# A change to a kernel

A Trainium2 kernel in raw Bass. Each change is traced through the code before it is run; then its result is given, and at the end why.

## The inputs

From the reference program:

~~~python
D_MODEL = 2048
BATCH = 1
SEQ = 256
DEPTH = 2
N_A_LAYERS = DEPTH // 2
N_B_LAYERS = DEPTH - N_A_LAYERS
S5_WIDTH = D_MODEL
S5_GROUP = 16
S5_GROUPS = S5_WIDTH // S5_GROUP
S5_STATE = 64
DT_MIN = 1e-3
DT_MAX = 1e-1
FOX_HEAD_DIM = 128
FOX_HEADS = D_MODEL // FOX_HEAD_DIM
FOX_WIDTH = FOX_HEADS * FOX_HEAD_DIM
Q_BLOCK = 128
RMS_EPS = 1e-6
NEG_INF = -1e30
F32 = jnp.float32
CHUNK = 64
EPS = 1e-6
NEG_INF_2 = -1e30
ROPE_BASE = 10000.0
RET_HEADS = 8
RET_DK = 128
RET_DV = 256
RET_QK_W = RET_HEADS * RET_DK
RET_V_W = RET_HEADS * RET_DV
MLA_HEADS = 16
MLA_Q_RANK = 512
MLA_KV_RANK = 512
MLA_NOPE = 128
MLA_ROPE = 64
MLA_DV = 128
MLA_V_W = MLA_HEADS * MLA_DV
N_BRANCH = 2
IN_SPLITS = (RET_QK_W, RET_QK_W, RET_V_W, RET_V_W, MLA_Q_RANK, MLA_KV_RANK, MLA_ROPE, MLA_V_W, N_BRANCH * D_MODEL)
D_IN = 2 * RET_QK_W + 2 * RET_V_W + MLA_Q_RANK + MLA_KV_RANK + MLA_ROPE + MLA_V_W + N_BRANCH * D_MODEL
_drawn_inputs = setup_inputs
def setup_inputs(seed=0):
    out = dict(first_inputs(seed))
    for name, value in second_inputs(seed + 1).items():
        if name != "x":
            out[name + "_2"] = value
    return out
def setup_inputs(seed=0):
    import zlib
    import numpy as np
    out = dict(_drawn_inputs(seed))
    spreads = {}
    factors = {'s5_a_re': 8.0,
     's5_b_glu': 8.0,
     'kv_norm': 3.648,
     'b_mod_2': 8.0,
     'g_norm_2': 8.0,
     'g_cq_2': 8.0,
     'g_ckv_2': 8.0,
     'w_uq_2': 5.787,
     'g_final_2': 2.82}
    for name, (base, spread) in spreads.items():
        noise = np.random.default_rng([zlib.crc32(name.encode()), seed]).standard_normal(out[name].shape)
        drawn = base * np.exp(spread * noise) if base else spread * noise
        out[name] = __import__('jax').numpy.asarray(drawn.astype(out[name].dtype))
    for name, factor in factors.items():
        out[name] = (out[name] * factor).astype(out[name].dtype)
    return out
~~~

## The kernel

This version passes the check below. Parts that the changes do not touch are left out, as marked.

~~~python
from contextlib import ExitStack
import math
import numpy as np
import concourse.bass as bass
from concourse import mybir
F32 = mybir.dt.float32
F32R = mybir.dt.float32r
I32 = mybir.dt.int32
ALU = mybir.AluOpType
ACT = mybir.ActivationFunctionType
AXX = mybir.AxisListType.X
P = 128
T = 256
D = 2048
KT = D // P
EPS = 1e-6
# ... lines 17 to 22 left out
FOX_H, MLA_H, RET_H = 16, 16, 8
FOX_SCALE = 128 ** -0.5
# ... lines 25 to 52 left out
JOBS, NBLOCKS = plan()
# ... lines 54 to 73 left out
SPLITS = [("pre0", 4), ("gelu", 4), ("s5gated", 4), ("kv", 4), ("pre1", 4), ("foxgated", 4)] + \
# ... lines 75 to 84 left out
SPLIT_BEFORE = running(SPLITS)
STAGED_BEFORE = running([(n, g) for n, g in SPLITS if n[:-1] not in ("mlagated", "retgated") and n not in ("gelu", "foxgated")])
NSQUARES = {n: k for n, k, _ in NORMS}
TILE_NORMS = [n for n, k, _ in NORMS if k == KT]
COLUMN_NORMS = [n for n, _, f in NORMS if f == D]
# ... lines 90 to 95 stand in the diff
    return j - FOX_FIRST - 1 if job == "q" else KT - FOX_FIRST - 1 + j
ROPE_L = 8 + 1 + 2 * MLA_G
def hybrid_program(nc, x_t, x_p, wstream, modstream, vecs, s5_adt, s5_b, s5_c, s5_cbd, s5_skip, fox_bf, positions,
                   eye, rope_inv, masks, decay, out):
    K = 1024
    BASE, TOP = 16512, 229344
    with ExitStack() as ctx:
# ... lines 103 to 117 left out
        xs = at("xs", [P, KT, 2, T], F32R, o_xs)
# ... lines 119 to 123 left out
        w1, w2, w3 = (at(f"w{i + 1}", [P, KT, T], F32, o_w[i]) for i in range(3))
        stg = at("stg", [P, 2, 4, T], F32, o_stg)
        ident = at("ident", [P, P], F32, take(512))
        part = at("part", [P, P], F32, take(512))
# ... lines 128 to 134 left out
        rstd = at("rstd", [P, T], F32, take(K))
        ms = at("ms", [P, 2], F32, take(32))
# ... lines 137 to 183 left out
        acc = [ctx.enter_context(nc.psum_tensor(f"acc{i}", [P, 512], F32)) for i in range(2)]
        bank = [ctx.enter_context(nc.psum_tensor(f"bank{i}", [P, 512], F32)) for i in range(6)]
# ... lines 186 to 188 left out
        def sem(name):
            if name not in sems:
                sems[name] = ctx.enter_context(nc.semaphore(name))
            return sems[name]
# ... lines 193 to 200 left out
        x_loaded = [sem(f"x_loaded{g}") for g in range(4)]
        cbd_loaded = sem("cbd_loaded")
        b_loaded = [sem(f"b_loaded{i}") for i in range(2)]
        def bcast(ap2, n):
            return ap2.rearrange("p (a m) -> p a m", a=1).to_broadcast([ap2.shape[0], n, ap2.shape[1]])
# ... lines 206 to 211 left out
        def group(buf):
            return lambda g: buf[:, 4 * g:4 * g + 4, :]
        def vcol(name):
            return lambda i: vec[:, VEC_AT[name] + i:VEC_AT[name] + i + 1]
        def stg_half(g):
            return stg[:, g % 2, :, :]
# ... lines 218 to 223 left out
            def link(ins):
                n[0] += 1
                ins.then_inc(s, 1)
                eng.wait_ge(s, n[0])
            return link
        def blocks_of(eng, key, block, side=None, fresh=False):
# ... lines 230 to 258 left out
        def before_last(side, early, last=KT - 1):
# ... lines 260 to 265 left out
        def split_ahead(key, j):
            b0, _, nb, _ = JOBS[key]
            return not isinstance(j, int) or b0 + j + SPL < NBLOCKS
        def pieces(key, j):
            b0, _, nb, per = JOBS[key]
            if per == 1 or per == "values":
                return None, True
            return (b0 + j - 1 + SPL, per[j]), key[1][:3] == "ukv" and j == nb - 1
# ... lines 274 to 286 stand in the diff
                return head_tile(g, 6 + jt)
            return head_tile(g, jt) if jt < 6 else head_tile(g + 1, jt - 2)
        def values_read(key, j):
            return 12 * VALUE_JOBS.index(key) + 3 * (j // 4) + j % 4 + 1
        def value_half(key, jt, src, h):
            o, q = divmod(jt, 2)
# ... lines 293 to 322 left out
            return range(kept[0], kept[1])
        engines = ctx.enter_context(ExitStack())
        block = engines.enter_context(nc.Block())
# ... lines 326 to 336 stand in the diff
            for i in range(2):
                sp.dma_start(s5braw[i][:, :, :, :], s5_b[:, :, group_pairs(i), :]).then_inc(b_loaded[i], 16)
            sp.dma_start(cbd[:, :, :, :], s5_cbd[0]).then_inc(cbd_loaded, 16)
            for n in range(2, RAW):
                sp.dma_start(raw[n][:, :], wstream[n]).then_inc(raw_loaded[n], 16)
            whole = NBLOCKS // RAW
            with sp.Fori(1, whole) as i:
                for s in range(RAW):
                    sp.wait_ge(w_lo_done, i * RAW + (s - RAW + 1))
                    sp.dma_start(raw[s][:, :], wstream[bass.ds(i * RAW + s, 1), :, :].rearrange("a p n -> (a p) n")
                                 ).then_inc(raw_loaded[s], 16)
            for n in range(whole * RAW, NBLOCKS):
                sp.wait_ge(w_lo_done, n - RAW + 1)
                sp.dma_start(raw[n % RAW][:, :], wstream[n]).then_inc(raw_loaded[n % RAW], 16)
            for g in range(4):
                sp.wait_ge(sem("result_ready"), g + 1)
                sp.dma_start(group(out)(g), group(w1)(g)).then_inc(sem("result_stored"), 16)
            sp.wait_ge(sem("result_stored"), 64)
        @block.gpsimd
# ... lines 356 to 362 stand in the diff
                    pool.wait_ge(sem("s5_w0"), g)
                    pool.dma_start(s5braw[(g + 1) % 2][:, :, :, :], s5_b[:, :, group_pairs(g + 1), :]
                                   ).then_inc(sem(f"b_again{g - 1}"), 16)
# ... lines 366 to 383 left out
        def _(act):
            link = linked(act, "act_step")
            def split_hi(n, s):
                slot = s % RAW
                act.wait_ge(raw_loaded[slot], n * 4 + (16 - 4 * slot))
                act.activation(whi[s % SPL][:, :], raw[slot][:, :], ACT.Copy).then_inc(w_hi_done, 1)
# ... lines 390 to 395 left out
            def project(key, side=None, held=False):
                b0 = JOBS[key][0]
                def one(j, s):
                    piece, whole = pieces(key, j)
                    if key in VALUE_JOBS and j % 4 < 3:
                        act.wait_ge(sem("values_read"), values_read(key, j))
# ... lines 402 to 407 stand in the diff
                                act.wait_ge(acc_summed, t)
                            act.activation(one_half_tile(key, jt), acc[par % 2][:, 0:T], ACT.Copy).then_inc(acc_summed, 1)
                            continue
                        if is_value(key, jt):
                            to, half = value_half(key, jt, acc[par % 2], 1)
                            act.activation(to, half, ACT.Copy).then_inc(acc_low_copied, 1)
                            continue
# ... lines 415 to 417 left out
                        if positive(j, t - 1):
                            act.wait_ge(acc_summed, t - 1)
                        act.activation(acctmp[:, par % 2, :], acc[par % 2][:, T:2 * T], ACT.Copy,
                                       scale=FOX_SCALE if key == (None, "q") else 1.0).then_inc(acc_low_copied, 1)
# ... lines 422 to 424 left out
            def z_copy(j, t):
# ... lines 426 to 429 left out
                act.activation(tile(w2, j), acc[t % 2][:, 0:T], ACT.Copy).then_inc(acc_summed, 1)
# ... lines 431 to 433 left out
            def square_tile(name, buf, ready, n0, weight=None):
                def side(j):
                    act.wait_ge(ready, n0 + j + 1)
                    if j >= 8:
                        act.wait_ge(sq_used, SQ_BEFORE[name] + j - 7)
                    act.activation(stg_tiles[:, j % 8, :], buf[:, j, :], ACT.Square).then_inc(sq_done, 1)
                    if name == "final":
                        act.activation(w1[:, j, :], h[:, j, :], ACT.Copy, scale=vcol("g_final")(j)).then_inc(sem("final_weighted"), 1)
                    if weight:
                        act.wait_ge(sq_done, SQ_BEFORE[name] + j + 1)
                        act.activation(buf[:, j, :], buf[:, j, :], ACT.Copy, scale=vcol(weight)(j)).then_inc(sem("post_weighted"), 1)
                return side
            def squares(name, src, staging):
                for g in range(NSQUARES[name]):
                    if g >= 2:
                        act.wait_ge(sq_used, SQ_BEFORE[name] + g - 1)
                    act.activation(staging(g), src(g), ACT.Square).then_inc(sq_done, 1)
            def modulate(name, mv):
                for g in range(4):
                    act.wait_ge(sem("norm_scaled"), 4 * (name == "pre_l1") + g + 1)
                    for k in range(4):
                        i = 4 * g + k
                        last = act.activation(stg_half(g)[:, k, :], stg_half(g)[:, k, :], ACT.Identity, scale=gsc[:, i:i + 1],
                                              bias=mv[:, i:i + 1])
                    last.then_inc(x_staged, 1)
                    split_x(name, stg_half, xs, JOBS[(0 if name == "pre_l0" else 1, "rq")][1], (g,))
            def root(name):
                act.wait_ge(ms_ready, NORM_NO[name] + 1)
                of = ms if name in COLUMN_NORMS else rstd
                act.activation(of[:, :], of[:, :], ACT.Sqrt).then_inc(ms_rooted, 1)
            def split_x(name, src, dst, tiles, groups=None, key=None):
                if tiles:
                    act.wait_ge(acc_done, tiles)
                for g in groups or range(SPLIT_GROUPS[name]):
                    if key:
                        act.wait_ge(sem("x_released"), released(key, g))
                    if name in STAGED_BEFORE:
                        act.wait_ge(x_staged, STAGED_BEFORE[name] + g + 1)
                    act.activation(dst[:, 4 * g:4 * g + 4, 0, :], src(g), ACT.Copy).then_inc(x_hi_done, 1)
            def swap_halves(x, swapped):
                act.activation(swapped[0:64], x[64:P], ACT.Copy, scale=-1.0)
                act.activation(swapped[64:P], x[0:64], ACT.Copy).then_inc(rope_swapped, 1)
# ... lines 476 to 479 left out
            def attend_slot(a0, k, heads):
                if k + 1 < heads:
                    i, a = k + 1, a0 + k + 1
                    act.wait_ge(sem("att_max"), a + 1)
                    for n, (lo, hi) in enumerate(((0, 128), (128, 384))):
                        last = act.activation(smx[:, i % 2, lo:hi], smx[:, i % 2, lo:hi], ACT.Exp,
                                              bias=stat[:, i % 2, 2 + n:3 + n], accum_out=stat[:, i % 2, 4 + n:5 + n])
                    last.then_inc(sem("att_exp"), 1)
                if 0 <= k - 1 < heads:
# ... lines 489 to 492 left out
                    act.activation(ptx[:, i % 2, :], bank[2][:, 0:384], ACT.Copy).then_inc(sem("att_copied"), 1)
            act.wait_ge(sem("adt_loaded"), 16)
# ... lines 495 to 516 stand in the diff
                    act.wait_ge(sem("v_ready"), 3)
                for j in range(4):
                    act.activation(state[:, :, :, 0:NCH - 1].rearrange("p r (q k j) c -> p q j k r c", q=SG, j=4)[:, g, j, :, :, :],
                                   bank[j][:, :].rearrange("p (k r c) -> p k r c", k=4, r=2)[:, :, :, 0:NCH - 1], ACT.Copy
# ... lines 521 to 527 left out
            def take_b(g, i):
# ... lines 529 to 531 left out
                for m in range(2):
                    last = act.activation(bt[:, d, r, :, 64 * m:64 * m + 64], src[:, :, 64 * m:64 * m + 64], ACT.Copy,
                                          scale=half_mask(m))
                last.then_inc(sem("bt_ready"), 1)
            def take_k(g):
                act.wait_ge(sem("k_done"), 4 * (g + 1))
                src = bank[2][:, :].rearrange("p (d k c) -> p d k c", d=CH, k=4)
                for m in range(2):
                    c = slice(GC * m, GC * m + GC)
                    last = act.activation(kc[:, g, :, :, c], src[:, :, :, c], ACT.Copy, scale=half_mask(m))
                last.then_inc(sem("k_copied"), 1)
            def spread_k(g):
# ... lines 544 to 548 left out
                for j in range(4):
                    rows = slice(32 * j, 32 * j + 32)
                    last = act.activation(k128[rows, :, :, rows], kc[rows, g, :, :, :], ACT.Copy)
                last.then_inc(sem("k_spread"), 1)
            def keep_states(b):
                n = min(4, NCH - 2 - 4 * b)
                act.wait_ge(sem("s5_scanned"), 4 * (4 * b + n))
                act.activation(state[:, :, :, 4 * b + 1:4 * b + 1 + n],
                               ring[:, 4 * (b % 3):4 * (b % 3) + n, :, :].rearrange("p n r m -> p r m n"), ACT.Copy
                               ).then_inc(sem("states_kept"), 1)
            def u_side(j):
                g, i = divmod(j, 4)
                if i == 0 and g:
                    take_e(g - 1)
                take_b(g, 2 * i)
# ... lines 564 to 569 stand in the diff
                    take_e(SG - 1)
                if 1 <= j <= SG:
                    take_y(j - 1)
# ... lines 573 to 576 left out
                if j == 8:
                    act.activation(cact[:, :], vec[:, VEC_AT["c"]:VEC_AT["c"] + KT], ACT.Sigmoid).then_inc(sem("c_sigmoid"), 1)
# ... lines 579 to 583 left out
            def take_yc(g):
# ... lines 585 to 587 left out
                for m in range(2):
                    last = act.activation(ycs[g][:, 0:2, :, :, m, :].rearrange("p t s j c -> p (t s j) c"),
                                          ybank[g % 2][0][:, :].rearrange("p (n c) -> p n c", c=GC), ACT.Copy, scale=row_mask(m))
                last.then_inc(sem("yc_first"), 1)
# ... lines 592 to 594 left out
            def gelu_hi(g):
                act.wait_ge(sem("gelu_done"), g + 1)
                act.activation(xs[:, 4 * g:4 * g + 4, 0, :], group(w1)(g), ACT.Copy).then_inc(x_hi_done, 1)
            act.wait_ge(acc_done, 32)
# ... lines 599 to 612 left out
            def glu_gate(g, tiles=range(4)):
                act.wait_ge(acc_summed, JOBS[(None, "glu")][1] + 4 * g + tiles[-1] + 1)
                for i in tiles:
                    ins = act.activation(w3[:, 4 * g + i, :], w3[:, 4 * g + i, :], ACT.Sigmoid, bias=vcol("b_glu")(4 * g + i))
                    if i == 2:
                        ins.then_inc(sem("glu_most"), 1)
# ... lines 619 to 629 stand in the diff
                glu_gate(3, range(3))
            project((None, "glu"), side=before_last(glu_side, gated_early), held=True)
            glu_gate(3, (3,))
            split_held((None, "glu"))
            split_x("s5gated", group(w1), xs, JOBS[(None, "s5out")][1], (3,))
            project((None, "s5out"), side=square_tile("post0", w3, acc_summed, JOBS[(None, "s5out")][1], "norm_post0"), held=True)
            split_held((None, "s5out"))
            root("post0")
            for g in range(4):
                if g >= 2:
                    act.wait_ge(sq_used, SQ_BEFORE["mid"] + g - 1)
                act.wait_ge(sem("residual"), g + 1)
                act.activation(stg_half(g), group(h)(g), ACT.Square).then_inc(sq_done, 1)
# ... lines 643 to 645 left out
            act.wait_ge(x_lo_done, SPLIT_BEFORE["kv"] + 4)
# ... lines 647 to 658 left out
            def forget(j):
                if j == 0:
                    act.wait_ge(sem("forget_in"), 1)
                    link(act.activation(fcum[0:FOX_H, 1, :], fcum[0:FOX_H, 0, :], ACT.Abs))
                    act.activation(fcum[0:FOX_H, 1, :], fcum[0:FOX_H, 1, :], ACT.Exp, scale=-1.0).then_inc(sem("forget_exp"), 1)
# ... lines 664 to 669 left out
            def z_gate(g, tiles=range(4), turn=0):
                first = 4 * g + tiles[0]
                act.wait_ge(acc_summed, JOBS[(None, "foxz")][1] + 4 * g + tiles[-1] + 1)
# ... lines 673 to 681 left out
            def fox_hi(groups, key):
                for g in groups:
# ... lines 684 to 686 left out
                    act.activation(xs[:, 4 * g:4 * g + 4, 0, :], group(w3)(g), ACT.Copy).then_inc(x_hi_done, 1)
# ... lines 688 to 698 left out
            for l in range(2):
# ... lines 700 to 805 left out
                def back_side(j):
# ... lines 807 to 816 left out
                    if 6 <= j < 10:
                        act.activation(group(w3)(j - 6), group(w3)(j - 6), ACT.Sigmoid).then_inc(sem("gb_gate"), 1)
# ... lines 819 to 826 left out
                project((l, "out"), side=square_tile(nxt, h, sem("h_updated"), KT * l), held=True)
# ... lines 828 to 831 left out
        def _(dve):
# ... lines 833 to 849 left out
            def mod_step(mod, j, s):
                dve.wait_ge(mod_loaded[s % 2], j * 8 + (8 * (mod * MOD_STEPS - s % 2) + 16))
                scale = cact[:, bass.ds(j, 1)] if not isinstance(j, int) else cact[:, j:j + 1]
                if isinstance(j, int) and j == 0:
                    if mod:
                        dve.wait_ge(mod_reduced, 4 * mod)
                    dve.tensor_scalar(modacc[:, :], modw[s % 2][:, :], scale, None, ALU.mult).then_inc(mod_acc, 1)
                    return
                dve.wait_ge(mod_acc, j + MOD_STEPS * mod)
                dve.scalar_tensor_tensor(out=modacc[:, :], in0=modw[s % 2][:, :], scalar=scale, in1=modacc[:, :],
                                         op0=ALU.mult, op1=ALU.add).then_inc(mod_acc, 1)
# ... lines 861 to 864 left out
            def project(key, dest, rows=P, side=None, turn=lambda ap: ap, held=False):
# ... lines 866 to 870 left out
                def one(j, s):
                    if mod is not None:
                        for step in mod_steps_beside(key, j):
                            mod_step(mod, step, s if not isinstance(step, int) else step)
                    piece, whole = pieces(key, j)
                    for t, par, jt, q in tiles_of(key, j, s):
                        if piece:
                            lo_piece(*piece, q)
# ... lines 879 to 884 stand in the diff
                        if is_value(key, jt):
                            to, half = value_half(key, jt, acc[par % 2], 0)
                            dve.tensor_copy(to, half).then_inc(acc_summed, 1)
                            continue
                        if key == (None, "q"):
                            dve.scalar_tensor_tensor(out=dest(jt), in0=acc[par % 2][:, 0:T], scalar=FOX_SCALE,
                                                     in1=acctmp[:, par % 2, :], op0=ALU.mult, op1=ALU.add).then_inc(acc_summed, 1)
                        else:
                            dve.tensor_tensor(out=dest(jt), in0=turn(acc[par % 2][0:rows, 0:T]),
                                              in1=turn(acctmp[0:rows, par % 2, :]), op=ALU.add).then_inc(acc_summed, 1)
# ... lines 895 to 897 left out
                if mod is not None:
# ... lines 899 to 901 left out
                    dve.tensor_tensor(out=modv[l][:, 8 * c:8 * c + 8], in0=bank[3][:, 0:8], in1=vec[:, b:b + 8],
                                      op=ALU.add).then_inc(mod_added, 1)
# ... lines 904 to 907 left out
            def sum_squares(name, j):
                dve.wait_ge(sq_done, SQ_BEFORE[name] + j + 1)
                if j == 0:
                    return
                if j == 1:
                    tt(rstd[:, :], stg_tiles[:, 0, :], stg_tiles[:, 1, :], ALU.add).then_inc(sq_used, 2)
                    return
                dve.wait_ge(sq_used, SQ_BEFORE[name] + j)
                tt(rstd[:, :], rstd[:, :], stg_tiles[:, j % 8, :], ALU.add).then_inc(sq_used, 1)
# ... lines 917 to 925 left out
            def rms(name):
                if name in TILE_NORMS:
                    dve.wait_ge(sem("tiles_summed"), TILE_NORMS.index(name) + 1)
                else:
                    dve.wait_ge(sq_used, SQ_BEFORE[name] + NSQUARES[name])
                of, n = (ms, 2) if name in COLUMN_NORMS else (rstd, T)
                dve.tensor_scalar(of[:, :], bank[0][:, 0:n], 256 / OVER[name], EPS, ALU.mult, ALU.add).then_inc(ms_ready, 1)
                dve.wait_ge(ms_rooted, NORM_NO[name] + 1)
                dve.reciprocal(of[:, :], of[:, :]).then_inc(rstd_ready, 1)
                if name in COLUMN_NORMS:
                    dve.wait_ge(sem("rstd_spread"), COLUMN_NORMS.index(name) + 1)
                    link(dve.tensor_copy(rstd[:, :], bank[4][:, 0:T]))
                else:
                    dve.wait_ge(rstd_ready, NORM_NO[name] + 1)
            def split_x(name, src, dst, g):
                dve.wait_ge(x_hi_done, SPLIT_BEFORE[name] + g + 1)
                dve.tensor_tensor(out=dst[:, 4 * g:4 * g + 4, 1, :], in0=src(g), in1=dst[:, 4 * g:4 * g + 4, 0, :].bitcast(F32),
                                  op=ALU.subtract).then_inc(x_lo_done, 1)
# ... lines 944 to 963 left out
            def add_normed(src, total):
                for g in range(5):
                    if g < 4:
                        dve.wait_ge(sem("post_weighted"), KT * total + 4 * g + 4)
                        tt(group(src)(g), group(src)(g), bcast(rstd[:, :], 4), ALU.mult).then_inc(sem("post_scaled"), 1)
                    if g:
                        dve.wait_ge(sem("post_scaled"), 4 * total + g)
                        tt(group(h)(g - 1), group(h)(g - 1), group(src)(g - 1), ALU.add).then_inc(sem("residual"), 1)
# ... lines 972 to 982 left out
            def tt(out_, a, b, op):
                return dve.tensor_tensor(out=out_, in0=a, in1=b, op=op)
# ... lines 985 to 989 left out
            def attend_slot(a0, k, heads, scale, kind, finish, shift=None):
                if k + 1 < heads:
# ... lines 992 to 995 left out
                    if shift:
                        for n, (lo, hi) in enumerate(((0, 128), (128, 384))):
                            last = dve.scalar_tensor_tensor(out=smx[:, i % 2, lo:hi], in0=bank[i % 2][:, lo:hi], scalar=shift(n, i),
# ... lines 999 to 1013 left out
                if 0 <= k - 2 < heads:
                    i, a = k - 2, a0 + k - 2
                    dve.wait_ge(sem("att_out"), a + 1)
                    finish(i, bank[4 + i % 2][:, 0:T]).then_inc(sem("att_stored"), 1)
# ... lines 1018 to 1020 left out
            dve.wait_ge(sem("s5_dt"), 1)
            tt(S[1], ar, S[0], ALU.mult).then_inc(sem("s5_angle"), 1)
# ... lines 1023 to 1035 stand in the diff
            link(tt(abi, S[2], S[4], ALU.mult))
            link(dve.tensor_scalar(S[6], abr, 1.0, None, ALU.subtract))
            tt(S[7], ar, ar, ALU.mult)
            link(tt(S[8], ai, ai, ALU.mult))
            link(tt(S[7], S[7], S[8], ALU.add))
            link(dve.reciprocal(S[7], S[7]))
            tt(S[8], S[6], ar, ALU.mult)
            link(tt(S[9], abi, ai, ALU.mult))
            link(tt(S[8], S[8], S[9], ALU.add))
            tt(S[9], S[6], ai, ALU.mult)
            link(tt(S[10], abi, ar, ALU.mult))
            link(tt(S[9], S[9], S[10], ALU.subtract))
            tt(C[0], S[8], S[7], ALU.mult)
            link(tt(C[2], S[9], S[7], ALU.mult))
# ... lines 1050 to 1065 stand in the diff
                return tt(w[:, :, :, :, :], twice(w[:, :, :, 1, :]), twice(wtmp[:, :, :, :]), ALU.add)
            def first_power(g):
                ps = group_pairs(g)
                dve.wait_ge(b_loaded[g] if g < 2 else sem(f"b_again{g - 2}"), 16)
# ... lines 1070 to 1077 stand in the diff
            def next_power(g, d):
                ps = group_pairs(g)
                if d == 1 and g:
# ... lines 1081 to 1102 left out
            def output_power(v, parts=range(3)):
                src, out_, tmp = (vgen[v - 1] if v else craw), vgen[v], vtmp[v][:, :, :]
                turn = by_pair(5, every, True)[:, 0, :, :]
                for part in parts:
# ... lines 1107 to 1112 left out
                    if part == 2:
                        link(tt(tmp, src[:, 0, :, :], turn, ALU.mult))
                        tt(out_[:, 1, :, :], out_[:, 1, :, :], tmp, ALU.add).then_inc(sem("v_ready"), 1)
                        dve.wait_ge(sem("v_ready"), v + 1)
            def u_side(j):
                g, i = divmod(j, 4)
                if j == 0:
                    carry_constants()
# ... lines 1121 to 1126 stand in the diff
                    dve.memset(state[:, :, :, NCH - 1:NCH], 0.0).then_inc(sem("state_end_zeroed"), 1)
                if j == 4:
                    dve.wait_ge(sem("c_loaded"), 16)
                    output_power(0)
                if j == 8:
                    output_power(1)
                if i == 1:
# ... lines 1134 to 1139 stand in the diff
                    next_power(g + 1, 1)
            project((None, "u"), lambda j: tile(w1, j), side=u_side)
            same = s5c[:, 7:8, :].to_broadcast([P, 2, PAIRS])
# ... lines 1143 to 1145 left out
            def scan_step(c):
# ... lines 1147 to 1153 left out
                tt(hsame, hsame, state[:, :, :, c], ALU.add).then_inc(scanned, 1)
                dve.wait_ge(scanned, n0 + 3)
                tt(ring[:, (c - 1) % 12, :, :], hsame, hcross, ALU.add).then_inc(scanned, 1)
# ... lines 1157 to 1170 left out
            tt(cact[:, :], cact[:, :], vec[:, VEC_AT["c"]:VEC_AT["c"] + KT], ALU.mult).then_inc(sem("cact_ready"), 1)
            def take_yc(g):
# ... lines 1173 to 1175 left out
                for m in range(2):
                    last = dve.tensor_scalar(ycs[g][:, 2:4, :, :, m, :].rearrange("p t s j c -> p (t s j) c"),
                                             ybank[g % 2][1][:, :].rearrange("p (n c) -> p n c", c=GC), row_mask(m), None, ALU.mult)
                last.then_inc(sem("yc_second"), 1)
            def y_add(g):
                for b in range(2):
                    dve.wait_ge(sem("y_turned"), 2 * g + b + 1)
                    y = w1[:, 4 * g + 2 * b:4 * g + 2 * b + 2, :]
                    tt(y, y, bank[4 + b][:, :].rearrange("p (a t) -> p a t", a=2), ALU.add).then_inc(sem("y_added"), 1)
# ... lines 1185 to 1190 left out
            split_x("gelu", group(w1), xs, 0)
            take_yc(3)
            y_add(2)
            split_x("gelu", group(w1), xs, 1)
            y_add(3)
            split_x("gelu", group(w1), xs, 2)
            split_x("gelu", group(w1), xs, 3)
# ... lines 1198 to 1211 stand in the diff
                dve.wait_ge(x_staged, STAGED_BEFORE["s5gated"] + g + 1)
                split_x("s5gated", group(w1), xs, g)
            def gated_early():
                for g in range(3):
                    gated_lo(g)
            project((None, "glu"), lambda j: tile(w3, j), side=before_last(glu_side, gated_early), held=True)
# ... lines 1218 to 1252 left out
            def forget(j):
                if j == 0:
                    dve.tensor_scalar(F[0], krope[0:FOX_H, :], bfv[:, :], None, ALU.add).then_inc(sem("forget_in"), 1)
                    dve.wait_ge(sem("forget_exp"), 1)
                    dve.tensor_scalar(F[1], F[1], 1.0, None, ALU.add).then_inc(sem("forget_1p"), 1)
# ... lines 1258 to 1466 left out
        def _(pe):
# ... lines 1468 to 1478 left out
            def project(key, x_split, fresh=None, cols=P, kts=KT, side=None):
                b0 = JOBS[key][0]
                def one(j, s):
                    pe.wait_ge(w_lo_done, j + (b0 + 1))
                    w = (b0 + s) % SPL
                    if key in VALUE_JOBS:
                        o, k4 = divmod(j, 4)
                        for q in range(2):
                            mm = values(JOBS[key][1] + 2 * o + q, q, w, x_split, 4 * k4, k4 == 0, k4 == 3)
                            if k4 == 3:
                                mm.then_inc(acc_done, 1)
# ... lines 1490 to 1492 left out
                    for t, par, jt, q in tiles_of(key, j, s):
                        if is_value(key, jt):
                            values(t, q, w, x_split, 0, True, True).then_inc(acc_done, 1)
                            continue
                        if positive(j, t - 1):
                            pe.wait_ge(acc_summed, t - 1)
                        for k in range(kts):
                            if fresh and isinstance(j, int) and j == 0 and q == 0 and k % 4 == 0:
                                pe.wait_ge(x_lo_done, SPLIT_BEFORE[fresh] + k // 4 + 1)
# ... lines 1502 to 1515 left out
                        mm.then_inc(acc_done, 1)
# ... lines 1517 to 1527 left out
            def sum_tiles(name):
                pe.wait_ge(sq_used, SQ_BEFORE[name] + KT)
                for m in range(2):
# ... lines 1531 to 1540 stand in the diff
                n = NSQUARES[name]
                for g in range(n):
                    pe.wait_ge(sq_done, SQ_BEFORE[name] + g + 1)
                    for k in range(4):
                        for m in range(2):
                            mm = pe.matmul(bank[0][:, m:m + 1], staging(g)[:, k, m * P:(m + 1) * P], part[:, 0:1],
                                           start=(g == 0 and k == 0 and m == 0), stop=(g == n - 1 and k == 3), skip_group_check=True)
                    mm.then_inc(sq_used, 1)
                spread(name)
            def rms(name, staging):
                n = NSQUARES[name]
                for g in range(n):
                    pe.wait_ge(sq_done, SQ_BEFORE[name] + g + 1)
                    for k in range(4):
                        mm = pe.matmul(bank[0][:, 0:T], part[:, :], staging(g)[:, k, :],
                                       start=(g == 0 and k == 0), stop=(g == n - 1 and k == 3))
                    mm.then_inc(sq_used, 1)
            def attend_slot(a0, k, heads, scores, value):
                if k + 1 < heads:
# ... lines 1560 to 1562 left out
                    scores(i, bank[i % 2]).then_inc(sem("att_scores"), 1)
# ... lines 1564 to 1571 left out
                if 0 <= k - 2 < heads:
# ... lines 1573 to 1576 left out
                    o = bank[4 + i % 2]
                    v = value(i)
                    pe.matmul(o[:, 0:T], v[:, 0:P], ptx[:, i % 2, 0:T], start=True, stop=False, skip_group_check=True)
# ... lines 1580 to 1593 stand in the diff
                pe.wait_ge(sem(f"s5_w{d}"), g + 1)
                if n >= 2:
                    pe.wait_ge(sem("bt_ready"), n - 1)
                for k in range(4):
                    mm = pe.transpose(bank[4 + i % 2][:, k * P:(k + 1) * P],
                                      wgen[d % 2][:, r, 4 * k:4 * k + 4, :, :].rearrange("q p a c -> q (p a c)"), ident[:, :])
                mm.then_inc(sem("b_turned"), 1)
            def kernels(g, d):
# ... lines 1602 to 1608 left out
                for k in range(4):
                    for r in range(2):
                        for j in range(4):
                            at_k = (4 * d + k) * 2 * GC
                            mm = pe.matmul(bank[2][32 * j:32 * j + 32, at_k:at_k + 2 * GC],
                                           wgen[d % 2][:, r, 4 * k + j, :, :].rearrange("q a c -> q (a c)"),
                                           cbd[:, r, 4 * k + j, :], start=(r == 0), stop=(r == 1 and d > 0),
                                           skip_group_check=True)
                            if k == 3 and r == 1 and 0 < d:
                                mm.then_inc(sem("k_done") if d == CH - 1 else sem("k_half"), 1)
                    if d == 0:
                        for j in range(4):
                            mm = pe.matmul(bank[2][32 * j:32 * j + 32, at_k:at_k + 2 * GC], ident[:, 32 * j:32 * j + 32],
                                           skipd[:, 4 * g + k, :], start=False, stop=True, skip_group_check=True)
                            if k == 3:
# ... lines 1624 to 1629 stand in the diff
                    for r in range(2):
                        at_k = (2 * k + r) * NCH
                        for s in range(CH):
                            for j in range(4):
                                rows = slice(32 * j, 32 * j + 32)
                                mm = pe.matmul(bank[j][:, at_k:at_k + NCH], bt[rows, CH - 1 - s, r, k, :],
# ... lines 1636 to 1638 left out
            def within(g):
                pe.wait_ge(sem("k_spread"), g + 1)
                pe.wait_ge(sem("y_copied"), 2 * g)
                for k in range(4):
                    at_k = k % 2 * T
                    for d in range(CH):
                        mm = pe.matmul(bank[4 + k // 2][:, at_k + NCH * d:at_k + T], k128[:, d, k, :], w1[:, 4 * g + k, 0:T - NCH * d],
                                       start=(d == 0), stop=(d == CH - 1), skip_group_check=True)
                    if k % 2:
                        mm.then_inc(sem("y_done"), 1)
            def u_side(j):
# ... lines 1650 to 1663 stand in the diff
                    ends(SG - 1)
                if 1 <= j <= SG:
                    within(j - 1)
# ... lines 1667 to 1709 left out
            pe.wait_ge(ms_ready, NORM_NO["post0"] + 1)
# ... lines 1711 to 1714 left out
            def fox_scores(i, b):
                pe.wait_ge(acc_summed, JOBS[(None, "q")][1] + i + 1)
# ... lines 1717 to 1719 left out
                return pe.matmul(b[:, 0:384], two_hot[:, i:i + 1].to_broadcast([P, P]), key_gate[:, :], start=False, stop=True,
                                 skip_group_check=True)
# ... lines 1722 to 1868 left out
def lay_out(x, norm_pre, norm_post, s5_w_in, s5_a_re, s5_a_im, s5_log_dt, s5_b_re, s5_b_im, s5_c_re, s5_c_im, s5_d,
# ... lines 1870 to 1902 left out
    for l in range(2):
        w = w_in_2[l]
        cut = np.cumsum([0, 1024, 1024, 2048, 2048, 512, 512, 64, 2048, 2048, 2048])
        rq, rk, rv, rg, cq, ckv, kr, mg, ga, gb = (w[:, cut[i]:cut[i + 1]] for i in range(10))
        stream += [blocks(rq), blocks(rk), value_blocks(rv)]
        stream += [blocks(m) for m in (ga, rg, cq, ckv, halves(np.concatenate([kr, kr], axis=1)), mg)]
        uq = w_uq_2[l].reshape(512, MLA_H, 192)
        ukv = w_ukv_2[l].reshape(512, MLA_H, 256)
# ... lines 1911 to 1935 left out
~~~

## The check

Each version is built for the chip and then run in the instruction-level simulator with its race detector on. The run must end, and the outputs must be finite and agree with the reference within bounds. A version can fail by a data race, a semaphore race, a deadlock, NaN or inf, wrong values, a read of memory that it has not written, or a refusal by the build. The simulator fills memory that was never written with NaN and refuses most reads of bytes that still belong to an earlier tile.

## Change 1, to the kernel above

~~~diff
--- before.py
+++ after.py
@@ -90,6 +90,8 @@
 RELEASES = [(None, "glu"), (None, "f"), (None, "foxz")] + [(l, n) for l in range(2) for n in ("gb3", "retproj", "mlaproj")]
 OVER = {n: f for n, _, f in NORMS}
 SPLIT_GROUPS = dict(SPLITS)
+U_RAW = 3
+Z_GATE_AT, Z_USED_AT = (1, 2, 5, 7), (4, 6, 7, 10)
 FOX_FIRST = 3
 FOX_SILU = 5
 def fox_slot_at(job, j):
@@ -274,13 +276,13 @@
         def is_value(key, jt):
             return key in VALUE_JOBS or (key[1][:3] == "ukv" and jt >= 4)
         def one_half(key, jt):
-            return key == (None, "z") or key[1][:2] == "uq" or (key[1][:3] == "ukv" and jt < 4)
+            return key in ((None, "u"), (None, "z")) or key[1][:2] == "uq" or (key[1][:3] == "ukv" and jt < 4)
         def low_copies(key, jt):
             if key[0] is None:
-                return 0 if key == (None, "u") else KT
+                return 2 * KT
             group = int(key[1][-1]) if key[1][:2] in ("uq", "uk", "gb") else MLA_G if key[1] in ("retproj", "mlaproj", "out") else 0
             n = group + MLA_G * key[0]
-            return KT + 10 * n + 2 * (n % 2) + (12 - 4 * (n % 2) if key[1][:2] in ("uk", "gb") else 0)
+            return 2 * KT + 10 * n + 2 * (n % 2) + (12 - 4 * (n % 2) if key[1][:2] in ("uk", "gb") else 0)
         def one_half_tile(key, jt):
             g = int(key[1][-1])
             if key[1][:3] == "ukv":
@@ -326,11 +328,11 @@
         @block.sync
         def _(sp):
             sp.dma_start(adt[:, :, :], s5_adt).then_inc(sem("adt_loaded"), 16)
-            for g in range(4):
-                sp.dma_start(h[:, 4 * g:4 * g + 4, :], x_p[:, 4 * g:4 * g + 4, :]).then_inc(x_loaded[g], 16)
             for dst, src in ((vec[:, :], vecs), (ident[:, :], eye), (invf[:, :], rope_inv),
                              (bfv[:, :], fox_bf)):
                 sp.dma_start(dst, src).then_inc(params_loaded, 16)
+            for g in range(4):
+                sp.dma_start(h[:, 4 * g:4 * g + 4, :], x_p[:, 4 * g:4 * g + 4, :]).then_inc(x_loaded[g], 16)
             for n in range(2):
                 sp.dma_start(raw[n][:, :], wstream[n]).then_inc(raw_loaded[n], 16)
             sp.dma_start(skipd[:, :, :], s5_skip).then_inc(sem("skip_loaded"), 16)
@@ -356,7 +358,7 @@
         def _(pool):
             pool.memset(part[:, :], 1.0 / 256).then_inc(sem("ones_set"), 1)
             pool.memset(ones_1[:, :], 1.0).then_inc(sem("ones_set"), 1)
-            pool.wait_ge(x_lo_done, SPLIT_BEFORE["pre0"] + 4)
+            pool.wait_ge(sem("pre0_folded"), 2)
             pool.dma_start(craw[:, :, :, :], s5_c).then_inc(sem("c_loaded"), 16)
             for g in range(1, SG):
                 if g + 1 < SG:
@@ -402,6 +404,8 @@
                     for t, par, jt, q in tiles_of(key, j, s):
                         if piece:
                             hi_piece(*piece, q)
+                        if key == (None, "u"):
+                            continue
                         act.wait_ge(acc_done, t + 1)
                         if key != (None, "z") and one_half(key, jt):
                             if key[1][:2] == "uq" and jt == 0:
@@ -495,22 +499,24 @@
             act.activation(sm[0][:, :], adt[:, 2, :], ACT.Exp).then_inc(sem("s5_dt"), 1)
             act.wait_ge(sem("s5_angle"), 1)
             act.activation(sm[2][:, :], sm[1][:, :], ACT.Exp).then_inc(sem("s5_mag"), 1)
+            def scaled_x(g):
+                act.wait_ge(x_loaded[g], 16)
+                for k in range(4 * g, 4 * g + 4):
+                    last = act.activation(w2[:, k, :], h[:, k, :], ACT.Copy, scale=vcol("norm_pre0")(k))
+                last.then_inc(x_staged, 1)
+                split_x("pre0", group(w2), xs, 0, (g,))
+            act.wait_ge(params_loaded, 64)
+            scaled_x(0)
             act.wait_ge(sem("s5_reduced"), 1)
             act.activation(sm[4][:, :], sm[4][:, :], ACT.Sin)
             act.activation(sm[5][:, :], sm[5][:, :], ACT.Sin).then_inc(sem("s5_sincos"), 1)
+            scaled_x(1)
+            split_hi(0, 0)
+            scaled_x(2)
+            scaled_x(3)
+            split_hi(1, 1)
             for g in range(4):
-                act.wait_ge(x_loaded[g], 16)
-                act.activation(group(w1)(g), group(h)(g), ACT.Square).then_inc(sem("pre0_square"), 1)
-            act.wait_ge(params_loaded, 64)
-            act.wait_ge(sem("pre0_square"), 4)
-            for k in range(KT):
-                last = act.activation(h[:, k, :], h[:, k, :], ACT.Copy, scale=vcol("norm_pre0")(k))
-                if k % 4 == 3:
-                    last.then_inc(sem("x_scaled"), 1)
-            root("pre0")
-            split_hi(0, 0)
-            split_x("pre0", stg_half, xs, 0)
-            split_hi(1, 1)
+                act.activation(group(h)(g), group(h)(g), ACT.Square).then_inc(sem("pre0_square"), 1)
             def take_e(g):
                 act.wait_ge(sem("e_done"), 4 * (g + 1))
                 if g == SG - 1:
@@ -564,6 +570,8 @@
                 take_b(g, 2 * i + 1)
                 if i == 3:
                     take_k(g)
+                if j == U_RAW - 1:
+                    root("pre0")
             project((None, "u"), side=u_side)
             def z_side(j):
                 if j == 0:
@@ -619,11 +627,13 @@
                     if i == 3:
                         ins.then_inc(sem("glu_gate"), 1)
             def glu_side(j):
-                if j < 4:
-                    if j >= 2:
-                        act.wait_ge(sem("z_used"), j - 1)
-                    act.activation(stg_half(j), group(w2)(j), ACT.Sigmoid).then_inc(sem("z_gate"), 1)
-                elif j % 4 == 0:
+                if j in Z_GATE_AT:
+                    g = Z_GATE_AT.index(j)
+                    act.wait_ge(sem("z_scaled"), g + 1)
+                    if g >= 2:
+                        act.wait_ge(sem("z_used"), g - 1)
+                    act.activation(stg_half(g), group(w2)(g), ACT.Sigmoid).then_inc(sem("z_gate"), 1)
+                if j and j % 4 == 0:
                     glu_gate(j // 4 - 1)
             def gated_early():
                 split_x("s5gated", group(w1), xs, 0, range(3), (None, "glu"))
@@ -879,6 +889,16 @@
                         if key == (None, "z"):
                             dve.wait_ge(acc_done, t + 1)
                             continue
+                        if key == (None, "u"):
+                            dve.wait_ge(acc_done, t + 1)
+                            if isinstance(j, int) and j < U_RAW:
+                                dve.tensor_copy(dest(jt), acc[par % 2][:, 0:T]).then_inc(acc_summed, 1)
+                            else:
+                                if j == U_RAW:
+                                    dve.wait_ge(sem("rstd_spread"), 1)
+                                    link(dve.tensor_copy(rstd[:, :], bank[0][:, T:2 * T]))
+                                tt(dest(jt), acc[par % 2][:, 0:T], rstd[:, :], ALU.mult).then_inc(acc_summed, 1)
+                            continue
                         if one_half(key, jt):
                             continue
                         dve.wait_ge(acc_low_copied, t + (1 - low_copies(key, jt)))
@@ -1023,13 +1043,22 @@
             link(tt(S[3], ai, S[0], ALU.mult))
             link(reduce_angle(S[4], S[3], S[6], False))
             reduce_angle(S[5], S[3], S[6], True).then_inc(sem("s5_reduced"), 1)
+            def pre0_lo(g):
+                dve.wait_ge(x_staged, STAGED_BEFORE["pre0"] + g + 1)
+                split_x("pre0", group(w2), xs, g)
+            def pre0_fold():
+                folded = sem("pre0_folded")
+                dve.wait_ge(sem("pre0_square"), 4)
+                for g in range(2):
+                    tt(group(h)(g), group(h)(g), group(h)(g + 2), ALU.add).then_inc(folded, 1)
+                dve.wait_ge(folded, 2)
+                tt(group(h)(0), group(h)(0), group(h)(1), ALU.add).then_inc(folded, 1)
+                for n in (2, 1):
+                    dve.wait_ge(folded, 5 - n)
+                    tt(h[:, 0:n, :], h[:, 0:n, :], h[:, n:2 * n, :], ALU.add).then_inc(folded if n == 2 else sq_done, 1)
+            pre0_lo(0)
             dve.wait_ge(sem("s5_mag"), 1)
             dve.wait_ge(sem("s5_sincos"), 1)
-            half = lambda a: w1[:, 2 * a:2 * a + 2, :]
-            for g in range(1, 4):
-                dve.wait_ge(sem("pre0_square"), g + 1)
-                link(tt(group(w1)(0), group(w1)(0), group(w1)(g), ALU.add))
-            tt(half(0), half(0), half(1), ALU.add).then_inc(sq_done, 1)
             C = [s5c[:, i, :] for i in range(16)]
             abr, abi = C[4], C[5]
             tt(abr, S[2], S[5], ALU.mult)
@@ -1050,16 +1079,10 @@
             dve.tensor_scalar(C[1], C[0], -1.0, None, ALU.mult)
             dve.tensor_scalar(C[6], abi, -1.0, None, ALU.mult)
             link(dve.tensor_copy(C[3], C[2]))
-            rms("pre0")
+            pre0_lo(1)
             split_lo(0, 0)
-            for g in range(5):
-                if g < 4:
-                    dve.wait_ge(sem("x_scaled"), g + 1)
-                    if g >= 2:
-                        dve.wait_ge(x_lo_done, SPLIT_BEFORE["pre0"] + g - 1)
-                    tt(stg_half(g), group(h)(g), bcast(rstd[:, :], 4), ALU.mult).then_inc(x_staged, 1)
-                if g:
-                    split_x("pre0", stg_half, xs, g - 1)
+            pre0_lo(2)
+            pre0_lo(3)
             def complex_mul(w, x, same, cross):
                 tt(w[:, :, :, 1, :], x, same, ALU.mult)
                 link(tt(wtmp[:, :, :, :], x[:, ::-1, :, :], cross, ALU.mult))
@@ -1070,8 +1093,6 @@
                 if g:
                     dve.wait_ge(sem("k_half"), 12 * g)
                     dve.wait_ge(sem("s5_w3"), g)
-                else:
-                    dve.wait_ge(x_lo_done, SPLIT_BEFORE["pre0"] + 4)
                 complex_mul(wgen[0], s5braw[g % 2][:, :, :, :], by_pair(0, ps, True), by_pair(2, ps, True)
                             ).then_inc(sem("s5_w0"), 1)
                 dve.wait_ge(sem("s5_w0"), g + 1)
@@ -1121,6 +1142,14 @@
                     dve.wait_ge(params_loaded, 64)
                     dve.memset(shift[:, 0:1], 0.0).then_inc(sem("shift_set"), 1)
                     tt(shift[:, 1:NCH], ident[:, 0:NCH - 1], ident[:, NCH:2 * NCH - 1], ALU.add).then_inc(sem("shift_set"), 1)
+                if j == 0:
+                    pre0_fold()
+                if j == U_RAW:
+                    dve.wait_ge(acc_summed, U_RAW)
+                    tt(w1[:, 0:U_RAW, :], w1[:, 0:U_RAW, :], bcast(rstd[:, :], U_RAW), ALU.mult).then_inc(sem("u_scaled"), 1)
+                if j == U_RAW - 1:
+                    dve.wait_ge(sq_used, 1)
+                    dve.tensor_scalar(ms[:, :], bank[0][:, 0:2], 256 / OVER["pre0"], EPS, ALU.mult, ALU.add).then_inc(ms_ready, 1)
                 if j == 15:
                     dve.wait_ge(sem("k_done"), 4 * SG)
                     output_power(2)
@@ -1134,6 +1163,9 @@
                     next_power(g, 2)
                 if i == 2:
                     next_power(g, 3)
+                    if j == U_RAW - 1:
+                        dve.wait_ge(ms_rooted, 1)
+                        dve.reciprocal(ms[:, :], ms[:, :]).then_inc(rstd_ready, 1)
                     if g + 1 < SG:
                         first_power(g + 1)
                 if i == 3 and g + 1 < SG:
@@ -1198,14 +1230,18 @@
             dve.wait_ge(sem("cact_ready"), 1)
             def glu_mul(g):
                 dve.wait_ge(sem("glu_gate"), g + 1)
+                dve.wait_ge(sem("z_used"), g + 1)
                 tt(group(w1)(g), group(w1)(g), group(w3)(g), ALU.mult).then_inc(x_staged, 1)
             def glu_side(j):
                 if j < 4:
-                    dve.wait_ge(sem("z_gate"), j + 1)
-                    link(tt(stg_half(j), stg_half(j), group(w2)(j), ALU.mult))
-                    tt(group(w1)(j), group(w1)(j), stg_half(j), ALU.mult).then_inc(sem("z_used"), 1)
-                if j == 4:
-                    dve.wait_ge(sem("z_used"), 4)
+                    if j == 0:
+                        dve.wait_ge(acc_summed, JOBS[(None, "glu")][1])
+                    tt(group(w2)(j), group(w2)(j), bcast(rstd[:, :], 4), ALU.mult).then_inc(sem("z_scaled"), 1)
+                if j in Z_USED_AT:
+                    g = Z_USED_AT.index(j)
+                    dve.wait_ge(sem("z_gate"), g + 1)
+                    link(tt(stg_half(g), stg_half(g), group(w2)(g), ALU.mult))
+                    tt(group(w1)(g), group(w1)(g), stg_half(g), ALU.mult).then_inc(sem("z_used"), 1)
                 if j in (5, 9, 13):
                     glu_mul(j // 4 - 1)
             def gated_lo(g):
@@ -1531,10 +1567,10 @@
                     mm = pe.matmul(bank[0][:, m:m + 1], rstd[:, m * P:(m + 1) * P], part[:, 0:1], start=True, stop=True)
                 mm.then_inc(sem("tiles_summed"), 1)
                 spread(name)
-            def spread(name):
+            def spread(name, to=bank[4]):
                 pe.wait_ge(rstd_ready, NORM_NO[name] + 1)
                 for m in range(2):
-                    mm = pe.matmul(bank[4][:, m * P:(m + 1) * P], ms[:, m:m + 1].to_broadcast([P, P]), ident[:, :],
+                    mm = pe.matmul(to[:, m * P:(m + 1) * P], ms[:, m:m + 1].to_broadcast([P, P]), ident[:, :],
                                    start=True, stop=True)
                 mm.then_inc(sem("rstd_spread"), 1)
             def column_rms(name, staging):
@@ -1580,14 +1616,7 @@
                     pe.matmul(o[:, P:T], v[:, P:T], ptx[:, i % 2, T:384], start=False, stop=True,
                               skip_group_check=True).then_inc(sem("att_out"), 1)
             pe.wait_ge(sem("ones_set"), 2)
-            pe.wait_ge(sq_done, 1)
-            for k in range(2):
-                for m in range(2):
-                    mm = pe.matmul(bank[0][:, m:m + 1], w1[:, k, m * P:(m + 1) * P], part[:, 0:1], start=(k == 0 and m == 0),
-                                   stop=(k == 1), skip_group_check=True)
-            mm.then_inc(sq_used, 1)
             pe.wait_ge(params_loaded, 64)
-            spread("pre0")
             def turn_b(g, i):
                 d, r = divmod(i, 2)
                 n = 8 * g + i
@@ -1624,6 +1653,7 @@
                                 mm.then_inc(sem("k_half"), 1)
             def ends(g):
                 pe.wait_ge(acc_summed, 4 * g + 4)
+                pe.wait_ge(sem("u_scaled"), 1)
                 pe.wait_ge(sem("bt_ready"), 8 * (g + 1))
                 pe.wait_ge(sem("k_copied"), g + 1)
                 for k in range(4):
@@ -1650,14 +1680,20 @@
                 g, i = divmod(j, 4)
                 if i == 0 and g:
                     ends(g - 1)
-                if j == 0:
-                    pe.wait_ge(params_loaded, 64)
+                if j == U_RAW - 1:
+                    pe.wait_ge(sq_done, 1)
+                    for m in range(2):
+                        mm = pe.matmul(bank[0][:, m:m + 1], h[:, 0, m * P:(m + 1) * P], part[:, 0:1], start=(m == 0), stop=True,
+                                       skip_group_check=True)
+                    mm.then_inc(sq_used, 1)
                 turn_b(g, 2 * i)
                 turn_b(g, 2 * i + 1)
                 if i == 1:
                     kernels(g, 0)
                 if i:
                     kernels(g, i)
+                if j == U_RAW - 1:
+                    spread("pre0", bank[0][:, T:2 * T])
             project((None, "u"), xs, fresh="pre0", side=u_side)
             def z_side(j):
                 if j == 0:
~~~

### Trace

1. Hunks, in diff order.
- Constants: `U_RAW`, `Z_GATE_AT`, `Z_USED_AT`.
- `one_half` now includes u; `low_copies` base becomes `2 * KT`.
- SP: parameters load before x.
- Pool: the `craw` DMA waits `pre0_folded` 2 instead of four `x_lo_done`.
- ACT `project`: skips the u drain.
- ACT prologue: `scaled_x` writes norm-weighted x into `w2` and the high split into `xs`; h is then squared in place.
- ACT u side: `root("pre0")` at j=2.
- ACT glu side: gates at new steps, waiting `z_scaled`.
- DVE `project`: drains u itself, raw for tiles 0..2, times `rstd` from tile 3.
- DVE prologue: `pre0_lo`, `pre0_fold`; the old square sum, `rms("pre0")` and the normalising loop go.
- `first_power(0)`: loses its `x_lo_done` wait.
- DVE u side: fold, `u_scaled`, ms, reciprocal.
- DVE glu side: scales `w2` by `rstd`.
- PE: `spread` takes a bank; the prologue sum is removed and reappears at u side j=2 in bank 0; `ends` waits `u_scaled`.

2. Count of low copies. DVE waits `t + (1 - low_copies(key, jt))` on `acc_low_copied`. Formerly only z's 16 tiles had no low copy. Now u's 16 have none either, because ACT executes `continue`. After u and z (t=32), the first glu tile waits 32+1-32 = 1, which is its own copy. The attention-layer formula gets the same extra 16. The u and z paths leave DVE's loop before this wait. The count is consistent.

3. Prologue. ACT runs `scaled_x(0)` after `params_loaded` 64, so `vec` is present; `x_loaded[0]` 16 covers h. Four copies write `w2[:, 0:4]`, `x_staged` becomes 1, and `split_x` waits STAGED_BEFORE+0+1 before copying into `xs`. Group 3 makes `x_staged` 4, the same total as before. DVE `pre0_lo(g)` waits `x_staged` g+1 and `x_hi_done` g+1, then subtracts. ACT needs `s5_reduced` before Sin; DVE increments it before `pre0_lo(0)`. `split_hi(0, 0)` comes before `scaled_x(2)`, and DVE's `split_lo(0, 0)` comes before `pre0_lo(2)`. No cycle.

4. Can DVE see h while ACT still squares it? The squares run on ACT after every scaled copy, in the same FIFO. The fold waits `pre0_square` 4. First trips: h[0:4]+=h[8:12] and h[4:8]+=h[12:16], folded=2. Then wait 2 and h[0:4]+=h[4:8], folded=3. For n=2, wait 5-2=3, h[0:2]+=h[2:4], folded=4. For n=1, wait 4, h[0]+=h[1], `sq_done`=1. Each dependent read has a semaphore wait, which the Trainium skill's Vector engine page requires for a same-engine read-after-write. Sixteen tiles reduce to one.

5. `craw` at folded 2: h groups 2 and 3 are dead by then, while groups 0 and 1 are still in use. The address of `craw` is left out; the wait is sound if `craw` lies in the dead half or outside h. The wait also follows all four `pre0_lo` in DVE's queue.

6. New use of `w2` at the start. Whether `s5braw`, `sm` or `wgen` share its bytes depends on layout lines left out. In the printed program `w2` is next written by z, after all u matmuls have read `xs`, so nothing printed conflicts. The missing wait in `first_power(0)` guarded the stg readers; stg is no longer written here.

7. The statistics chain at j=2: does it deadlock?
- PE waits `sq_done` 1 (DVE side j=0), writes bank 0 columns 0 and 1, `sq_used`=1. Column 0 has start=True and clears the bank's bits; column 1 without start therefore overwrites, as the Trainium skill's PSUM page states. `part` is 1/256.
- DVE waits `sq_used` 1, computes ms with 256/2048 and EPS, `ms_ready`=1, then does `next_power(0,3)`.
- PE continues with `turn_b(0,4)`, `turn_b(0,5)` and `kernels(0,2)`, which need power 2 (made by DVE at j=1) and `bt_ready` from ACT.
- ACT does `take_b` 4 and 5, fed by those turns, then `root`, `ms_rooted`=1.
- DVE takes the reciprocal, `rstd_ready`=1; PE `spread` writes bank 0 columns 256..511, `rstd_spread`=1.
- DVE `first_power(1)` waits `k_half` 12: three kernels of four each, all issued by PE before the spread.
No wait points backward.

8. Bank 0 conflict? The spread starts after `rstd_ready`, which follows DVE's read of the sums. DVE's `rstd` copy waits `rstd_spread`. The next writer is `ends(0)` at j=4, which waits `u_scaled` 1, issued after that linked copy. Kernels use bank 2 and turns banks 4 and 5. Closed.

9. u tiles: tiles 0..2 are copied raw. At j=3 the body waits `rstd_spread`, copies `rstd` under `link`, and scales tile 3. Does side j=3 follow the body? The loop in `blocks_of` is left out, but ACT's `square_tile` side waits for `acc_summed` of its own tile j, which needs ACT's body first; sides follow bodies. So `w1[:, 0:3]` is scaled with a written `rstd`, after `acc_summed` 3. Middle trip j=8: one tt from `acc` [0:T] and `rstd`, legal with one PSUM input. The last, j=15, is alike. `ends(0)` waits both `acc_summed` 4 and `u_scaled`; `within` runs in the z side. No reader sees raw u.

10. Semaphore mixing on `acc_summed`: DVE raises it for u and ACT for z. Could z tile 16 count before u tile 15? DVE also raised it for u before the change, so the handover is unchanged; its ordering wait would stand in left-out lines of `z_copy`.

11. z was left without `rstd`. At glu j=0 DVE waits `acc_summed` 32, then scales group j for j=0..3. `rstd` is not overwritten until post0. ACT gates at 1, 2, 5, 7 wait `z_scaled` 1..4; g=2 waits `z_used` 1 and g=3 waits 2, freeing the stg halves. DVE uses at 4, 6, 7, 10 wait `z_gate` 1, 2, 3, 4. For g=2: DVE j=4 gives `z_used` 1, ACT j=5 gates, DVE j=7 uses. `glu_mul` at 5, 9, 13 wants `z_used` 1, 2, 3, already issued at 4, 6, 7; group 3 wants 4, issued at 10. No deadlock, and `w1` is multiplied in order.

12. Mathematics: a per-token `rstd` commutes with the projection, and both u and z receive it once before any nonlinear use. Operands remain legal: PE reads SBUF, and the broadcast of ms is as before.

13. Weighing: no printed fault was found. The riskiest new access is `ends(0)` into bank 0 after the moved statistics; `pe.wait_ge(sem("u_scaled"), 1)` closes it. What remains is the unseen aliasing of `w2` and `craw`. The forecast is a pass.

Verdict before the run: it passes the check (chance of passing: 77 in 100).

### Result

The version failed with a data race.

~~~text
RaceCondition: Single-core race (core 0)
WRITE(whi0_55) without proper synchronization with prior op READ(whi0_55) which is DVE instruction #38, but this WRITE is only synchronized with DVE instructions through #17.
Prior Instruction I-4467 : DVE TensorTensor wait:S[w_hi_done]>=1 out=[dt.float32r@wlo0_57_set:[[2048, 128], [1, 2048]]] in=[dt.float32@raw0_51_set:[[2048, 128], [1, 2048]], dt.float32@whi0_55_set:[[2048, 128], [1, 2048]]] op=AluOpType.subtract  update:S[w_lo_done]++1
Current Instruction I-616 : ACT Activation wait:S[raw_loaded2]>=16 out=[dt.float32r@whi0_55_set:[[2048, 128], [1, 2048]]] in=[dt.float32@raw2_53_set:[[2048, 128], [1, 2048]], 0, 1, 0] func=ActivationFunctionType.Copy  update:S[w_hi_done]++1
~~~

## Trying a fix

The message sets a WRITE of `whi0` by ACT, waiting `raw_loaded2` >= 16, against a READ of it by DVE instruction #38; ACT is ordered behind DVE only through #17. By `raw_loaded` slot and operands, the write is `split_hi` for block 2 and the read is `split_lo(0, 0)`. Its call in ACT's `project` likely stands in left-out lines. Formerly `act.wait_ge(acc_done, t + 1)` preceded it: PE finishes tile 0 only after `w_lo_done` 1, which the DVE subtract raises. Change 1's `continue` for u jumps over that wait, so ACT follows neither DVE's reads nor PE's matmuls. A repair must restore the wait for every u tile. `acc_done` covers both readers; `w_lo_done` alone would leave PE's reads open. DVE's z branch already waits before its `continue`.

~~~diff
--- before.py
+++ after.py
@@ -405,7 +405,7 @@
                         if piece:
                             hi_piece(*piece, q)
+                        act.wait_ge(acc_done, t + 1)
                         if key == (None, "u"):
                             continue
-                        act.wait_ge(acc_done, t + 1)
                         if key != (None, "z") and one_half(key, jt):
                             if key[1][:2] == "uq" and jt == 0:
~~~

ACT again reaches the next weight split only after PE finished tile t, so both readers of that `whi` slot are done. Counts do not move, and DVE still drains u. The new risk is a cycle at j=2: `root` now follows `acc_done` 3, and PE's `spread` waits for it. With PE's body before its side, as is likely, nothing waits backward. Unseen aliasing of `w2`, `craw` or `wgen` could still show a hidden race. A pass is likelier than not. Chance of passing: 77 in 100.

The patched version passed the check.

The run confirms that the hoisted wait removes the race and that no cycle forms at j=2; the patched version was not run on a chip. It cures the fault: DVE still drains u, and ACT gives up only running ahead of PE's tiles. The try's "PE's reads" of `whi` rest on left-out matmul lines, a guess that the message, naming only DVE, does not test. The call of `split_hi` in ACT's `project` also stands in left-out lines; the pass bears out that it comes after the hoisted wait. No hunk is proven alone.

## Why change 1 failed

A weight slot may be rewritten only after a wait that reaches its last readers. `split_hi` itself waits only for `raw_loaded`, so before the change the drain's wait was what freed the slot. The rule comes from the code and the message. The same overwrite could happen on a chip and give wrong values: the Trainium skill's architecture page says that engines run in parallel, synchronized only through semaphores.

The trace in hindsight. No step visited the wait that `continue` skips. Step 1 reduced the hunk to "skips the u drain", step 2 checked only the `acc_low_copied` count, and step 3 compared `split_hi(0, 0)` and `split_lo(0, 0)` for a cycle, not for slot reuse. Step 2's "only z's 16 tiles had no low copy" is too strong, though not the cause: the printed `one_half` gave the `uq` tiles and the first four of each `ukv` job none either.

The printed `split_hi` has one wait, and PE's `project` shows that `acc_done` implies `w_lo_done`. Asking what else ordered ACT behind the slot's readers would have shown the gap.

Step 10 left the `acc_summed` handover to unprinted lines of `z_copy`; the run of the patched version shows no fault there. In step 13 the riskiest access, `ends(0)`, was not where the failure came, and the claim that only the unseen aliasing of `w2` and `craw` remained was false, since the skipped wait stood in printed lines, though the call that it ordered did not.

To carry over. When a wait leaves an engine, as when a drain moves to another engine and its wait goes with it, list every later write on the old engine, such as a weight split into a reused slot, and check that each still has a wait reaching that slot's last readers.
